# A change to a kernel

A Trainium2 kernel in Tile. Each change is traced through the code before it is run; then its result is given, and at the end why.

## The inputs

From the reference program:

~~~python
D_MODEL = 1024
BATCH = 1
SEQ = 1024
DEPTH = 2
DEC_BATCH = 1
DEC_SEQ = 64
PAST_LEN = 128
CHUNK = 64
N_META = 16
N_MIXERS = 2
N_GDN_LAYERS = (DEPTH + 1) // 2
N_RWKV_LAYERS = DEPTH // 2
EPS = 1e-6
D_FF = -(-8 * D_MODEL // (3 * 256)) * 256
GDN_HEADS = 8
GDN_DK = 128
GDN_DV = 128
GDN_KDIM = GDN_HEADS * GDN_DK
GDN_VDIM = GDN_HEADS * GDN_DV
GDN_QKV = 2 * GDN_KDIM + GDN_VDIM
GDN_IN = GDN_QKV + GDN_VDIM + 2 * GDN_HEADS
CONV_W = 4
RWKV_N = 64
RWKV_HEADS = D_MODEL // RWKV_N
D_DECAY_LORA = max(32, int(round(1.8 * D_MODEL ** 0.5 / 32)) * 32)
D_AAA_LORA = max(32, int(round(1.8 * D_MODEL ** 0.5 / 32)) * 32)
D_GATE_LORA = max(32, int(round(0.6 * D_MODEL ** 0.8 / 32)) * 32)
N_MU = 6
GN_EPS = 64e-5
kernel_name = 'hybrid_gdn_rwkv7_stream_step'
_first_inputs = setup_inputs
_narrow_inputs = setup_inputs
~~~

The reference program's inputs, by name, type and shape:

~~~text
x_prompt: float32 [1, 1024, 1024]
x_sample: float32 [1, 64, 1024]
cache_gdn_conv: float32 [1, 1, 3, 3072]
state_gdn: float32 [1, 1, 8, 128, 128]
cache_rwkv_shift: float32 [1, 1, 1, 1024]
state_rwkv: float32 [1, 1, 16, 64, 64]
meta_tokens: float32 [16, 1024]
norm_mix: float32 [2, 1024]
norm_ffn: float32 [2, 1024]
norm_final: float32 [1024]
gdn_w_in: float32 [1, 1024, 4112]
gdn_conv_w: float32 [1, 4, 3072]
gdn_a_log: float32 [1, 8]
gdn_dt_bias: float32 [1, 8]
gdn_o_norm: float32 [1, 128]
gdn_w_out: float32 [1, 1024, 1024]
rwkv_mu: float32 [1, 6, 1024]
rwkv_w0: float32 [1, 1024]
rwkv_w1: float32 [1, 1024, 64]
rwkv_w2: float32 [1, 64, 1024]
rwkv_a0: float32 [1, 1024]
rwkv_a1: float32 [1, 1024, 64]
rwkv_a2: float32 [1, 64, 1024]
rwkv_g1: float32 [1, 1024, 160]
rwkv_g2: float32 [1, 160, 1024]
rwkv_k_k: float32 [1, 1024]
rwkv_k_a: float32 [1, 1024]
rwkv_r_k: float32 [1, 16, 64]
rwkv_w_r: float32 [1, 1024, 1024]
rwkv_w_k: float32 [1, 1024, 1024]
rwkv_w_v: float32 [1, 1024, 1024]
rwkv_w_o: float32 [1, 1024, 1024]
rwkv_ln_w: float32 [1, 1024]
rwkv_ln_b: float32 [1, 1024]
ffn_w_gate: float32 [2, 1024, 2816]
ffn_w_up: float32 [2, 1024, 2816]
ffn_w_down: float32 [2, 2816, 1024]
~~~

## The kernel

This version passes the check below. Parts that the changes do not touch are left out, as marked.

~~~python
import math
from contextlib import ExitStack
import concourse.bass as bass
import concourse.tile as tile
from concourse import mybir
from concourse.masks import make_identity
from concourse._compat import with_exitstack
F32 = mybir.dt.float32
F32R = mybir.dt.float32r
AF = mybir.ActivationFunctionType
ALU = mybir.AluOpType
PSUM = bass.MemoryType.PSUM
DRAM = bass.MemoryType.DRAM
P = 128
D = 1024
KT = 8
T = 1104
# ... lines 18 to 22 left out
EPS = 1e-6
FULL = [(0, 336), (336, 384), (720, 384)]
# ... lines 25 to 31 stand in the diff
    nc = tc.nc
    ins = dict(zip(_INS, aps))
# ... lines 34 to 36 left out
    def uid(s):
        _n[0] += 1
        return f"{s}{_n[0]}"
    cp = ctx.enter_context(tc.tile_pool(name="cp", bufs=1))
    wp = None
    def set_wp(es, raw, wb):
        nonlocal wp
        wp = es.enter_context(tc.tile_pool(name=uid("wp"), bufs=wb, reuse_waits="tile"))
        rawb[0] = raw
    rawb = [3]
    pp = None
    pb = {}
    def set_ps(es, **bufs):
        nonlocal pp, pb
        pb = bufs
        pp = es.enter_context(tc.tile_pool(name=uid("pp"), bufs=1, space=PSUM, reuse_waits="tile"))
    def psA():
        return pp.tile([P, 512], F32, tag="A", bufs=pb["A"], name=uid("psA"))
    def psB():
        return pp.tile([P, 512], F32, tag="B", bufs=pb["B"], name=uid("psB"))
    def psC():
        return pp.tile([P, 512], F32, tag="C", bufs=pb["C"], name=uid("psC"))
    ident = cp.tile([P, P], F32, name="ident")
# ... lines 60 to 67 left out
    def lnexp_tables():
        nc_pre = tc.keep_in_program_order(nc.scalar.preload_act_table_set("natural_log_exp_and_others"))
        return tc.issue_after(nc_pre.ins)
    def pool(es, name, bufs=1, **kw):
        return es.enter_context(tc.tile_pool(name=uid(name), bufs=bufs, reuse_waits="tile", **kw))
    def split(h, l, src):
        nc.scalar.copy(h, src)
        nc.vector.tensor_tensor(l, src, h.bitcast(F32), ALU.subtract)
    def wunit(src):
        a = src.shape[1] if len(src.shape) == 3 else 1
        raw = wp.tile([P, D], F32, tag="raw", bufs=rawb[0], name=uid("raw"))
        dst = raw.rearrange("p (a b) -> p a b", a=a) if a > 1 else raw
        nc.sync.dma_start(dst, src)
        h = wp.tile([P, KT, P], F32R, tag="wh", name=uid("wh"))
        l = wp.tile([P, KT, P], F32R, tag="wl", name=uid("wl"))
        split(h.rearrange("p a b -> p (a b)"), l.rearrange("p a b -> p (a b)"), raw)
        return h, l
    def colunit(w, c0):
        return wunit(w[:, c0:c0 + P].rearrange("(k p) c -> p k c", p=P))
    def mm3(ps, w, x, ks, n, first=True, last=True):
# ... lines 88 to 95 left out
        set_ps(es, C=1)
        pst = pool(es, "pst")
        st = pst.tile([40, P], F32, name="st")
# ... lines 99 to 101 left out
        ps = psC()
# ... lines 103 to 107 left out
    def load_x(xT, done=()):
# ... lines 109 to 137 left out
        ps = psC()
# ... lines 139 to 203 left out
        c0, n = LIVE[gi]
# ... lines 205 to 229 left out
    def weave(*gens):
        st = [[sum(o), n, q] for n, q, *o in gens]
        while st:
            s = min(st, key=lambda e: e[0] / e[1])
            s[0] += 1
            try:
                next(s[2])
            except StopIteration:
                st.remove(s)
    def upto(n, q):
        for _ in range(n):
            next(q)
            yield
    def then(*gens):
        for q in gens:
            yield from q
    def substitute(tp, a, t, ks):
        for j in range(31):
            m = 31 - j
            for eng, lo, hi, tg in ((nc.vector, 0, min(ks, j + 1), "b32u"), (nc.gpsimd, ks, j + 1, "b32w")):
                if lo < hi:
                    c = hi - lo
                    sz = max((31 - i) * ((min(ks, i + 1) - lo) if lo == 0 else i + 1 - ks) for i in range(31))
                    w = tp.tile([P, sz], F32, tag=tg, bufs=1, name=uid(tg))
                    wv = w[:, :m * c].rearrange("p (i k) -> p i k", k=c)
                    eng.tensor_tensor(wv, a[:, j + 1:, j:j + 1].to_broadcast([P, m, c]),
                                      t[:, j:j + 1, lo:hi].to_broadcast([P, m, c]), ALU.mult)
                    eng.tensor_tensor(t[:, j + 1:, lo:hi], t[:, j + 1:, lo:hi], wv, ALU.subtract)
            if j % 2:
                yield
    def base_inverse(tp, d, beta, res):
        a = tp.tile([P, 32, 32], F32, tag="b32a", bufs=1, name=uid("b32a"))
# ... lines 262 to 264 left out
        t = tp.tile([P, 32, 32], F32, tag="b32t", bufs=1, name=uid("b32t"))
        nc.gpsimd.memset(t, 0.0)
        nc.gpsimd.memset(t.rearrange("p i k -> p (i k)")[:, ::33], 1.0)
        yield from substitute(tp, a, t, KG)
        tt = tp.tile([P, 32, 32], F32, tag="b32b", bufs=1, name=uid("b32tt"))
        nc.vector.transpose(tt.rearrange("p n i -> p i n"), t)
        tn = tp.tile([P, 32, 32], F32, tag="b32a", bufs=1, name=uid("b32tn"))
# ... lines 272 to 277 stand in the diff
        rv = raw.rearrange("p (a b) -> p a b", a=KT)
        nc.vector.memset(raw, 0.0)
        nc.sync.dma_start(rv[:, :, 0:8], w_in[:, 4096:4104].rearrange("(k p) c -> p k c", p=P))
        nc.sync.dma_start(rv[:, :, 32:40], w_in[:, 4104:4112].rearrange("(k p) c -> p k c", p=P))
        wh = wp.tile([P, KT, P], F32R, tag="wh", name=uid("wh"))
        wl = wp.tile([P, KT, P], F32R, tag="wl", name=uid("wl"))
# ... lines 284 to 294 left out
            mk = gc.tile([P, 2, P], F32, name="mk")
# ... lines 296 to 364 left out
                bt = gs.tile([8, 1152], F32, name="bt")
# ... lines 366 to 457 left out
                    at = tp.tile([P, 9, P], F32, tag="at", bufs=3, name=uid("at"))
# ... lines 459 to 539 left out
                        v1 = tp.tile([P, 9, 32], F32, tag="v1", bufs=1, name=uid("v1"))
# ... lines 541 to 694 left out
    def rwkv_consts(rc):
        c = {}
        st = rc.tile([112, P], F32, name="rst")
# ... lines 698 to 713 left out
        prm = rc.tile([P, 112], F32, name="prm")
        ps = psB()
# ... lines 716 to 721 stand in the diff
        nc.sync.dma_start(dx[:, :, c0:c0 + n], xs)
        with lnexp_tables():
            r = rms(tp, xs, n)
        for k in range(KT):
# ... lines 726 to 747 stand in the diff
            ka1 = rp.tile([P, 8], F32, name="ka1")
            o = pc["rwkv_k_a"]
            nc.vector.tensor_scalar(ka1, prm[:, o:o + 8], -1.0, 1.0, ALU.mult, ALU.add)
            bd1 = rp.tile([P, P], F32, name="bd1")
            nc.gpsimd.memset(bd1, 0.0)
            nc.gpsimd.memset(bd1[0:64, 0:64], 1.0)
            nc.gpsimd.memset(bd1[64:128, 64:128], 1.0)
            ev0 = [rp.tile([P, 384], F32, name=f"ev0{i}") for i in range(2)]
            for i in range(2):
# ... lines 757 to 767 stand in the diff
                for k in range(k0, k0 + nk):
                    d = mp.tile([P, 384], F32, tag="md", name=uid("md"))
                    mu = col("rwkv_mu", s * 8 + k)
                    for a, b in segs:
                        if nk == 4 and k % MV == 0:
                            nc.vector.tensor_scalar_mul(d[:, a:b], hnp[:, k, c0 + a:c0 + b], mu)
                        else:
                            nc.scalar.mul(d[:, a:b], hnp[:, k, c0 + a:c0 + b], mu)
                    if m < n:
                        nc.gpsimd.tensor_tensor(d[:, m:m + 1], prm[:, o + k:o + k + 1], mu, ALU.mult)
                    nc.vector.scalar_tensor_tensor(d[:, :n], hnp[:, k, c0 + 1:c0 + 1 + n],
                                                   omu[:, s * 8 + k:s * 8 + k + 1], d[:, :n], ALU.mult, ALU.add)
                    split(h[:, k - k0, :n], l[:, k - k0, :n], d[:, :n])
                return h, l
            def store(ps, n, g, f, name, func=AF.Copy, bias=0.0):
# ... lines 783 to 792 left out
                else:
# ... lines 794 to 797 left out
                        e = mp.tile([P, 384], F32, tag="ev", name=uid("ev"))
                    if func == AF.Copy and f % 2:
                        nc.vector.tensor_copy(e[:, 384 - n:], ps[:, :n])
                    elif func == AF.Copy:
                        nc.scalar.copy(e[:, 384 - n:], ps[:, :n])
# ... lines 803 to 824 stand in the diff
                R = w1.shape[1]
                w1v = w1.rearrange("(k p) c -> p k c", p=P)
                def rep(src, nrep):
                    raw = wp.tile([P, D], F32, tag="raw", bufs=rawb[0], name=uid("raw"))
                    m = src.shape[2]
                    for i in range(nrep):
                        nc.sync.dma_start(raw.rearrange("p (k c) -> p k c", k=KT)[:, :, i * m:(i + 1) * m], src)
                    h = wp.tile([P, KT, P], F32R, tag="wh", name=uid("wh"))
# ... lines 833 to 844 stand in the diff
                        hid.append(lp.tile([P, T], F32R, tag=t, bufs=1, name=uid("hid")))
                    for g, (c0, n) in enumerate(FULL):
                        c = slice(c0, c0 + n)
                        pss = [psA() for _ in us]
# ... lines 849 to 855 left out
                        for ui, ps in enumerate(pss):
# ... lines 857 to 865 left out
                            elif ui == 0:
                                split(hid[0][:, c], hid[1][:, c], t[:, :n])
                            else:
                                hb = hid[2]
# ... lines 870 to 900 stand in the diff
                lp = pool(es2, "rl", 2)
                sv0 = [lp.tile([P, 6, 65], F32, tag=f"sv0{i}", bufs=1, name=f"sv0{i}") for i in range(2)]
                sv1 = [lp.tile([P, 6, 65], F32, tag=f"sv1{i}", bufs=1, name=f"sv1{i}") for i in range(2)]
                for i in range(2):
                    nc.gpsimd.memset(sv0[i], 0.0)
# ... lines 906 to 917 stand in the diff
            sm = tp.tile([P, 6, 65], F32, tag="sm", bufs=1, name="sm")
            nc.gpsimd.memset(sm, 1.0)
            nc.gpsimd.memset(sm[:, :, 0:1], 0.0)
            kk0 = [tp.tile([P, 384], F32, tag=f"kk0{i}", bufs=1, name=f"kk0{i}") for i in range(2)]
# ... lines 922 to 924 left out
            def tmp(tag, shape=None):
                return tp.tile(shape or [P, 384], F32, tag=tag, name=uid(tag))
            def load(tag, k, f, g):
                t = tmp(tag)
                nc.sync.dma_start(t, dr[k][f, :, g * 384:(g + 1) * 384])
                return t
            def c3(t):
                return t.rearrange("p (c t) -> p c t", t=64)
            def post_k(ps, n, g, f):
# ... lines 934 to 950 left out
                pe, pi, pq = tmp("pe"), tmp("pi"), tmp("pq")
# ... lines 952 to 955 left out
                cs = slice(g * 384, (g + 1) * 384)
                nc.sync.dma_start(dr["PQ"][f, :, cs], pq)
                nc.vector.tensor_tensor(pe, kk, pe, ALU.mult)
                nc.sync.dma_start(dr["KR"][0, f, :, cs], pe)
                bh, kh = tmp("bh"), tmp("kh")
                nc.vector.tensor_tensor(bh, A, pi, ALU.mult)
# ... lines 962 to 982 stand in the diff
                ps = psC()
                nc.tensor.transpose(ps[:8, :P], t8, ident)
                o8 = tp.tile([8, P], F32, tag="o8", bufs=1, name=f"o8{i}")
                nc.vector.tensor_copy(o8, ps[:8, :P])
                nc.sync.dma_start(dst[0, 0].rearrange("o (k p) -> (o k) p", p=P), o8)
# ... lines 988 to 1001 stand in the diff
            nc.gpsimd.memset(bd64, 0.0)
# ... lines 1003 to 1139 stand in the diff
                    for r in HR:
                        nc.tensor.matmul(ps[r, ff * 64:ff * 64 + 64], S[r, ff], ident[r, r], start=True, stop=True)
                so = tp.tile([P, 4, 64], F32, tag="so", bufs=1, name=uid("so"))
                nc.scalar.copy(so.rearrange("p f v -> p (f v)"), ps[:, :256])
                nc.sync.dma_start(dst[0, 0, 8 * hf:8 * hf + 8].rearrange("(f q) i j -> (q i) f j", q=2), so)
            def psv():
# ... lines 1146 to 1152 stand in the diff
                    for q, r in enumerate(HR):
                        nc.vector.tensor_copy(W[r, q, 0], Sk[hf][r])
                for cc in range(3):
                    c = 3 * half + cc
# ... lines 1157 to 1186 left out
                    tmp = tp.tile([P, 4, 64], F32, tag="st", name=uid("st"))
# ... lines 1188 to 1197 left out
                    for ff in range(4):
                        for q, r in enumerate(HR):
                            nc.tensor.matmul(py[r, ff], W[r, q, cc, ff], us[ff][1][r, cc], start=False, stop=ff == 3)
# ... lines 1201 to 1206 stand in the diff
                cs = slice(g * 384 + o, (g + 1) * 384)
                for ff in range(4):
                    f = 4 * hf + ff
                    bv = tp.tile([P, 384], F32, tag="lbv", bufs=2, name=uid("lbv"))
# ... lines 1211 to 1232 left out
                for mp in range(4):
                    u = wunit(w_o[512 * hf:512 * hf + 512, 256 * mp:256 * mp + 256].rearrange("(k p) c -> p k c", p=P))
                    wv = [t.rearrange("p (k m) c -> p k m c", m=2) for t in u]
                    for mm in range(2):
                        m = 2 * mp + mm
                        xt = tp.tile([P, 384], F32, tag="xt", bufs=4, name=uid("xt"))
                        nc.sync.dma_start(xt[:, :n], dr["X"][:, m, c0:c0 + n])
                        ps = psC()
                        mm3(ps[:, :n], (wv[0][:, :, mm], wv[1][:, :, mm]), yy, range(4), n)
# ... lines 1242 to 1278 stand in the diff
    dqc = cp.tile([P, 9, 8], F32, name="dqc")
    dp_ = ctx.enter_context(tc.tile_pool(name="dp", bufs=1, space=DRAM))
    dx = dp_.tile([P, KT, T], F32, name="dx")
    if "gdn" in stages:
        dr = {k: dp_.tile([9, P, 8, P], F32, name="d" + k) for k in ("KN", "VB", "KD", "QG", "TT", "QK", "SZ")}
        dr["G"] = dp_.tile([8, 1152], F32, name="dG")
        with ExitStack() as es:
# ... lines 1286 to 1288 left out
            hn, ab, k0 = [], [], []
# ... lines 1290 to 1317 left out
    xs_ = ExitStack()
# ... lines 1319 to 1335 left out
    col, prm, pc = cst
    with ExitStack() as es:
        set_ps(es, A=4, B=3, C=1)
# ... lines 1339 to 1341 left out
        elif "rwkv" in stages:
            np_ = pool(es, "nt2", 2)
            for g in range(3):
                hand_over(np_, xT, g)
# ... lines 1346 to 1352 stand in the diff
        rwkv(xfull, xs_, dx, rs_, rc, col, prm, pc)
    else:
        for c0, n in FULL:
# ... lines 1356 to 1359 left out
        set_ps(es, A=4, B=3, C=1)
        set_wp(es, 3, 3)
        xT = xq.tile([P, KT, T], F32, name="xT2")
        for c0, n in LIVE:
# ... lines 1364 to 1374 left out
_INS = ['x_prompt', 'x_sample', 'cache_gdn_conv', 'state_gdn', 'cache_rwkv_shift', 'state_rwkv', 'meta_tokens',
# ... lines 1376 to 1383 left out
def kernel(**inputs):
# ... lines 1385 to 1391 left out
    for name in _INS:
        a = _np.ascontiguousarray(inputs[name])
        arrays[f"in_{name}_dram"] = a
        args.append(nc.dram_tensor(f"in_{name}_dram", a.shape, _mybir.dt.from_np(a.dtype), kind="ExternalInput").ap())
    for i, (shape, dtype) in enumerate(_OUTS):
        dt = _mybir.dt.from_np(_np.dtype(dtype))
        args.append(nc.dram_tensor(f"out_{i}_dram", shape, dt, kind="ExternalOutput").ap())
# ... lines 1399 to 1402 left out
~~~

## The check

Each version is built for the chip and then run in the instruction-level simulator with its race detector on. The run must end, and the outputs must be finite and agree with the reference within bounds. A version can fail by a data race, a semaphore race, a deadlock, NaN or inf, wrong values, a read of memory that it has not written, or a refusal by the build. The simulator fills memory that was never written with NaN and refuses most reads of bytes that still belong to an earlier tile. Tile gives a tile its slot at its first write; tiles of one tag take their slots in the order in which the code first writes them, while other ready work may be reordered; a deadlock over slots is found when the kernel is built.

## Change 1, to the kernel above

~~~diff
--- before.py
+++ after.py
@@ -25,7 +25,7 @@
 LIVE = [(16, 320), (336, 384), (720, 384)]
 L1, L2, L3, MV = 4, 3, 5, 2
 CH, BU, GR, TA, KS, KG, LT = 32, 24, 4, 16, 4, 8, 12
-IN = 23
+IN, D1, D2, GA = 23, 28, 12, 25
 OP, HO = 8, 2
 @with_exitstack
 def tile_trunk(ctx, tc, *aps, stages=("gdn", "ffn0", "rwkv", "ffn1"), dbg=None):
@@ -272,6 +272,7 @@
         nc.vector.transpose(tn.rearrange("p n k -> p k n"), t.rearrange("p i k -> p k i"))
         res.extend((tt, tn))
         yield
+    HR = (slice(0, 64), slice(64, 128))
     def abunit():
         w_in = ins["gdn_w_in"][0]
         raw = wp.tile([P, D], F32, tag="raw", bufs=rawb[0], name=uid("raw"))
@@ -716,6 +717,36 @@
         nc.tensor.transpose(ps[:, :112], st, ident[:112, :112])
         nc.vector.tensor_copy(prm, ps[:, :112])
         return lambda k, f: prm[:, c[k] + f:c[k] + f + 1], prm, c
+    def rep2(src, nrep):
+        raw = wp.tile([P, D], F32, tag="raw", bufs=rawb[0], name=uid("raw"))
+        m = src.shape[0]
+        for i in range(nrep):
+            nc.sync.dma_start(raw[i * m:(i + 1) * m], src)
+        return raw
+    def gates(tp, dr):
+        w2 = ins["rwkv_g2"][0]
+        hid = []
+        for i in range(3):
+            t = tp.tile([P, T], F32R, tag=f"hg{i}", bufs=1, name=uid("hg"))
+            nc.sync.dma_start(t.bitcast(F32), dr["HG"][i])
+            hid.append(t)
+        raws = [rep2(w2[0:128], 1), rep2(w2[128:160], 4)]
+        h, l, h2 = (tp.tile([P, KT, P], F32R, tag=f"g2{i}", bufs=1, name=uid("g2")) for i in range(3))
+        split(h.rearrange("p a b -> p (a b)"), l.rearrange("p a b -> p (a b)"), raws[0])
+        hf = h2.rearrange("p a b -> p (a b)")
+        nc.scalar.copy(hf, raws[1])
+        nc.vector.tensor_tensor(hf[64:128], raws[1][64:128], hf[64:128].bitcast(F32), ALU.subtract)
+        terms = [(h, hid[0]), (h, hid[1]), (l, hid[0]), (h2, hid[2])]
+        yield
+        for f in range(8):
+            for g, (c0, n) in enumerate(LIVE):
+                ps = psC()
+                for i, (w, x) in enumerate(terms):
+                    nc.tensor.matmul(ps[:, :n], w[:, f], x[:, c0:c0 + n], start=i == 0, stop=i == 3)
+                o = tp.tile([P, 384], F32, tag="go", bufs=2, name=uid("go"))
+                nc.scalar.copy(o[:, :n], ps[:, :n])
+                nc.sync.dma_start(dr["GT"][f, :, (g + 1) * 384 - n:(g + 1) * 384], o[:, :n])
+                yield
     def hand_over(tp, xT, g):
         c0, n = FULL[g]
         xs = xT[:, :, c0:c0 + n]
@@ -726,22 +757,21 @@
             nc.vector.scalar_tensor_tensor(xs[:, k], xs[:, k], g_mix[1][:, k:k + 1], r[:, :n], ALU.mult, ALU.mult)
     def rwkv(hnp, xs_, dx, dr, rc, col, prm, pc):
         dr["A"] = dp_.tile([8, P, 1152], F32, name="rA")
+        dr["HG"] = dp_.tile([3, P, T], F32, name="rHG")
         dr["PQ"] = dp_.tile([8, P, 1152], F32, name="rPQ")
         dr["SW"] = dp_.tile([8, P, 18, 65], F32, name="rSW")
         plb = rc.tile([P, 8, 18], F32, name="plb")
-        with ExitStack() as es:
+        with ExitStack() as esb, ExitStack() as esx:
+            Bx = rwkv_a(hnp, col, prm, pc, plb, dr, esb, esx)
+            xs_.close()
+            with lnexp_tables():
+                rwkv_b(col, plb, dr, Bx)
+    def rwkv_a(hnp, col, prm, pc, plb, dr, esb, esx):
+        C = math.exp(-0.5)
+        with ExitStack() as es0, ExitStack() as es:
+            rp = pool(es0, "ra0")
             set_ps(es, A=5, B=1, C=2)
             set_wp(es, 2, 4)
-            rwkv_a(hnp, col, prm, pc, plb, dr)
-        xs_.close()
-        with ExitStack() as es:
-            set_ps(es, A=3, B=3, C=2)
-            with lnexp_tables():
-                rwkv_b(col, plb, dr)
-    def rwkv_a(hnp, col, prm, pc, plb, dr):
-        C = math.exp(-0.5)
-        with ExitStack() as es:
-            rp = pool(es, "ra0")
             omu = rp.tile([P, 48], F32, name="omu")
             o = pc["rwkv_mu"]
             nc.vector.tensor_scalar(omu, prm[:, o:o + 48], -1.0, 1.0, ALU.mult, ALU.add)
@@ -757,11 +787,14 @@
                 nc.gpsimd.memset(ev0[i][:, 0:48], 0.0)
             mp = pool(es, "rm", 2)
             cnt = [0, 0, 0]
-            def mix(s, g, tg, k0=0, nk=KT):
+            def mix(s, g, tg, k0=0, nk=KT, over=False):
                 tp, tag, w = tg
                 c0, n = FULL[g]
                 h = tp.tile([P, nk, w or n], F32R, tag=tag + "h", bufs=KT // nk, name=uid("mxh"))
-                l = tp.tile([P, nk, w or n], F32R, tag=tag + "l", bufs=KT // nk, name=uid("mxl"))
+                if over:
+                    l = hnp[:, :, c0 + 1:c0 + 1 + n].bitcast(F32R)
+                else:
+                    l = tp.tile([P, nk, w or n], F32R, tag=tag + "l", bufs=KT // nk, name=uid("mxl"))
                 m = SPL - c0
                 segs = [(0, n)] if m >= n else [(0, m), (m + 1, n)]
                 o = pc["cache_rwkv_shift"]
@@ -803,22 +836,22 @@
                     else:
                         nc.scalar.activation(e[:, 384 - n:], ps[:, :n], func, bias=bias)
                     nc.sync.dma_start(dr[name][f, :, g * 384:(g + 1) * 384], e)
-            def dense(s, w, post):
+            def dense(s, w, post, gs=(0, 1, 2), over=False):
                 m = [None] * 3
                 def prep(g):
-                    m[g] = mix(s, g, (mp, f"mx{g}", 0))
+                    m[g] = mix(s, g, (mp, f"mx{g}", 0), over=over)
                 for fs in [(0, 1, 2), (3,), (4,), (5,), (6, 7)]:
                     us = [colunit(w, f * P) for f in fs]
                     if fs[0] == 0:
-                        prep(0)
-                    for g in range(3):
+                        prep(gs[0])
+                    for gi, g in enumerate(gs):
                         n = FULL[g][1]
                         for f, u in zip(fs, us):
                             ps = psA()
                             mm3(ps[:, :n], u, m[g], range(KT), n)
                             post(ps, n, g, f)
-                            if f == 0 and g < 2:
-                                prep(g + 1)
+                            if f == 0 and gi < 2:
+                                prep(gs[gi + 1])
                             yield
             def lora(lp, tags, s, w1, w2, name, func, func2, bias):
                 hid = []
@@ -833,12 +866,6 @@
                     l = wp.tile([P, KT, P], F32R, tag="wl", name=uid("wl"))
                     split(h.rearrange("p a b -> p (a b)"), l.rearrange("p a b -> p (a b)"), raw)
                     return h, l
-                def rep2(src, nrep):
-                    raw = wp.tile([P, D], F32, tag="raw", bufs=rawb[0], name=uid("raw"))
-                    m = src.shape[0]
-                    for i in range(nrep):
-                        nc.sync.dma_start(raw[i * m:(i + 1) * m], src)
-                    return raw
                 def stage1():
                     us = [rep(w1v, 2)] if R == 64 else [rep(w1v[:, :, 0:128], 1), rep(w1v[:, :, 128:160], 4)]
                     for t in tags:
@@ -870,31 +897,24 @@
                                 nc.scalar.copy(hb[:, c], t[:, :n])
                                 for r in (32, 96):
                                     nc.vector.tensor_tensor(hb[r:r + 32, c], t[r:r + 32, :n], hb[r:r + 32, c].bitcast(F32), ALU.subtract)
+                        if R > 64:
+                            for i in range(3):
+                                nc.sync.dma_start(dr["HG"][i, :, c], hid[i][:, c].bitcast(F32))
                         yield
                 def stage2():
-                    if R == 64:
-                        raw = rep2(w2, 2)
-                        h = wp.tile([P, KT, P], F32R, tag="wh", name=uid("wh"))
-                        l = wp.tile([P, KT, P], F32R, tag="wl", name=uid("wl"))
-                        split(h.rearrange("p a b -> p (a b)"), l.rearrange("p a b -> p (a b)"), raw)
-                        terms = [(h, hid[0]), (l, hid[0])]
-                    else:
-                        h, l = wunit(w2[0:128])
-                        raw = rep2(w2[128:160], 4)
-                        h2 = wp.tile([P, KT, P], F32R, tag="wh", name=uid("wh"))
-                        hf = h2.rearrange("p a b -> p (a b)")
-                        nc.scalar.copy(hf, raw)
-                        nc.vector.tensor_tensor(hf[64:128], raw[64:128], hf[64:128].bitcast(F32), ALU.subtract)
-                        terms = [(h, hid[0]), (h, hid[1]), (l, hid[0]), (h2, hid[2])]
+                    raw = rep2(w2, 2)
+                    h = wp.tile([P, KT, P], F32R, tag="wh", name=uid("wh"))
+                    l = wp.tile([P, KT, P], F32R, tag="wl", name=uid("wl"))
+                    split(h.rearrange("p a b -> p (a b)"), l.rearrange("p a b -> p (a b)"), raw)
                     for f in range(8):
                         for g, (c0, n) in enumerate(FULL):
                             ps = psA()
-                            for i, (w, x) in enumerate(terms):
-                                nc.tensor.matmul(ps[:, :n], w[:, f], x[:, c0:c0 + n], start=i == 0, stop=i == len(terms) - 1)
-                            store(ps, n, g, f, name, func2, col(bias, f) if bias else 0.0)
+                            nc.tensor.matmul(ps[:, :n], h[:, f], hid[0][:, c0:c0 + n], start=True, stop=False)
+                            nc.tensor.matmul(ps[:, :n], l[:, f], hid[0][:, c0:c0 + n], start=False, stop=True)
+                            store(ps, n, g, f, name, func2, col(bias, f))
                         yield
                 return stage1(), stage2()
-            d = dense(3, ins["rwkv_w_v"][0], lambda ps, n, g, f: store(ps, n, g, f, "V"))
+            d = dense(0, ins["rwkv_w_r"][0], lambda ps, n, g, f: store(ps, n, g, f, "R"))
             for _ in range(9):
                 next(d)
             with ExitStack() as es2:
@@ -906,12 +926,11 @@
                     nc.gpsimd.memset(sv1[i], 0.0)
                 w1, w2 = lora(lp, ("hid0",), 1, ins["rwkv_w1"][0], ins["rwkv_w2"][0], "SW", AF.Tanh, AF.Sigmoid, "rwkv_w0")
                 a1, a2 = lora(lp, ("hid1",), 4, ins["rwkv_a1"][0], ins["rwkv_a2"][0], "A", AF.Copy, AF.Sigmoid, "rwkv_a0")
-                g1, g2 = lora(lp, ("hid0", "hid2", "hid3"), 5, ins["rwkv_g1"][0], ins["rwkv_g2"][0], "GT", AF.Sigmoid,
+                g1, _ = lora(lp, ("hid0", "hid2", "hid3"), 5, ins["rwkv_g1"][0], ins["rwkv_g2"][0], "GT", AF.Sigmoid,
                               AF.Copy, None)
                 weave((6, w1), (L1, upto(L1, d)))
                 weave((8, w2), (6, a1), (L2, upto(L2, d)))
-                weave((8, a2), (6, g1), (9 - L1 - L2, upto(9 - L1 - L2, d)))
-                weave((8, g2), (L3, upto(L3, d)))
+                weave((8, a2), (6, g1), (L3, upto(L3, d)))
             for _ in d:
                 pass
             tp = pool(es, "rk", 2)
@@ -962,21 +981,6 @@
                 nc.sync.dma_start(dr["BK"][0, f, :, cs], bh)
                 nc.vector.tensor_tensor(kh, k2, pi, ALU.mult)
                 nc.sync.dma_start(dr["BK"][1, f, :, cs], kh)
-            def post_r(ps, n, g, f):
-                o = 384 - n
-                cs = slice(g * 384, (g + 1) * 384)
-                pq, kh, V = load("pq", "PQ", f, g), tmp("kh"), load("l0", "V", f, g)
-                nc.sync.dma_start(kh, dr["BK"][1, f, :, cs])
-                rt = kk0[f % 2] if g == 0 else tmp("kk")
-                nc.vector.tensor_tensor(rt[:, o:], ps[:, :n], pq[:, o:], ALU.mult)
-                nc.sync.dma_start(dr["KR"][1, f, :, cs], rt)
-                rb = tmp("k2")
-                nc.vector.scalar_tensor_tensor(rb, rt, col("rwkv_r_k", f), kh, ALU.mult, ALU.mult)
-                pn = psC()
-                nc.tensor.matmul(pn[:, :384], bd1, rb, start=True, stop=True)
-                bv = tmp("bh")
-                nc.vector.tensor_tensor(bv, pn[:, :384], V, ALU.mult)
-                nc.sync.dma_start(dr["BV"][f, :, cs], bv)
             for i, (dst, c) in enumerate(((p_shift, SPL), (s_shift, T))):
                 t8 = tp.tile([P, 8], F32, tag="t8", bufs=1, name=f"t8{i}")
                 nc.vector.tensor_copy(t8, hnp[:, :, c])
@@ -988,14 +992,174 @@
             with lnexp_tables():
                 for _ in dense(2, ins["rwkv_w_k"][0], post_k):
                     pass
-                for _ in dense(0, ins["rwkv_w_r"][0], post_r):
-                    pass
-    def rwkv_b(col, plb, dr):
-        HR = (slice(0, 64), slice(64, 128))
+            es.close()
+            set_ps(esb, A=3, B=3, C=2)
+            Bx = batches(dr, pool(esx, "rx", 2, side="right"))
+            with ExitStack() as es:
+                set_wp(es, 2, 3)
+                mp = pool(es, "rm3", 2)
+                def post_v(ps, n, g, f):
+                    o = 384 - n
+                    cs = slice(g * 384, (g + 1) * 384)
+                    pq, kh, rt = (mp.tile([P, 384], F32, tag=t, name=uid(t)) for t in ("pq", "kh", "rt"))
+                    nc.sync.dma_start(pq, dr["PQ"][f, :, cs])
+                    nc.sync.dma_start(kh, dr["BK"][1, f, :, cs])
+                    nc.sync.dma_start(rt, dr["R"][f, :, cs])
+                    nc.vector.tensor_tensor(rt, rt, pq, ALU.mult)
+                    nc.sync.dma_start(dr["KR"][1, f, :, cs], rt)
+                    nc.vector.scalar_tensor_tensor(kh, rt, col("rwkv_r_k", f), kh, ALU.mult, ALU.mult)
+                    pn = psC()
+                    nc.tensor.matmul(pn[:, :384], bd1, kh, start=True, stop=True)
+                    e = ev0[f % 2] if g == 0 else mp.tile([P, 384], F32, tag="ev", name=uid("ev"))
+                    nc.scalar.copy(e[:, o:], ps[:, :n])
+                    nc.sync.dma_start(dr["V"][f, :, cs], e)
+                    nc.vector.tensor_tensor(pq, pn[:, :384], e, ALU.mult)
+                    nc.sync.dma_start(dr["BV"][f, :, cs], pq)
+                d = dense(3, ins["rwkv_w_v"][0], post_v, (2, 1, 0), True)
+                weave((12, upto(12, d)), (D1, then(Bx.grams(0), Bx.inverse(0))))
+                weave((12, d), (D2, Bx.build(0, 0)))
+            return Bx
+    class batches:
+        def __init__(self, dr, tp):
+            self.tp, self.ty, self.b = tp, None, {}
+            self.dr = dr
+            mk = self.mk = self.one([P, 2, 64], "rmk")
+            nc.gpsimd.memset(mk, 1.0)
+            for r in HR:
+                for i, op in enumerate((ALU.is_gt, ALU.is_ge)):
+                    nc.gpsimd.affine_select(mk[r, i], mk[r, i], pattern=[[1, 64]], compare_op=op, fill=0.0,
+                                            base=0, channel_multiplier=-1)
+            self.mkb = mk.unsqueeze(1).to_broadcast([P, 3, 2, 64])
+            self.dp = self.one([P, 32, 32], "rdp")
+            nc.gpsimd.memset(self.dp[:, 24:32], 0.0)
+            self.ttf = [self.one([P, 24, 64], "ttf0")]
+            nc.gpsimd.memset(self.ttf[0], 0.0)
+        def one(self, shape, name):
+            return self.tp.tile(shape, F32, tag=name, bufs=1, name=name)
+        def second(self, tp):
+            self.ty = tp
+            self.ttf.append(tp.tile([P, 24, 64], F32, tag="ttf1", bufs=1, name="ttf1"))
+            nc.gpsimd.memset(self.ttf[1], 0.0)
+        def at(self, i):
+            return self.b.setdefault(i, {"W": [None, None], "u": [[], []], "y": [None, None]})
+        def grams(self, i):
+            g, hf, B, tp = i // 2, i % 2, self.at(i), self.tp
+            at = B["at"] = (self.ty if i % 2 else tp).tile([P, 24, 64], F32, tag=f"at{i % 2}", bufs=1, name=uid("at"))
+            cs = slice(g * 384, g * 384 + 384)
+            for ff in range(4):
+                f = 4 * hf + ff
+                b1 = tp.tile([P, 384], F32, tag="b1", bufs=1, name=uid("b1"))
+                k1 = tp.tile([P, 384], F32, tag="k1", bufs=1, name=uid("k1"))
+                nc.sync.dma_start(b1, self.dr["BK"][0, f, :, cs])
+                nc.sync.dma_start(k1, self.dr["KR"][0, f, :, cs])
+                ps = psB()
+                for j in range(6):
+                    c = slice(64 * j, 64 * j + 64)
+                    for r in HR:
+                        nc.tensor.matmul(ps[r, c], b1[r, c], k1[r, c], start=True, stop=True)
+                nc.scalar.copy(at[:, 6 * ff:6 * ff + 6], ps[:, :384].rearrange("p (c t) -> p c t", t=64))
+                yield
+        def build(self, i, half):
+            g, hf, B, tp, mk, mkb = i // 2, i % 2, self.at(i), self.tp, self.mk, self.mkb
+            z = (2 * i + half) % 3
+            tz = self.ty if z else tp
+            cs = slice(g * 384 + 192 * half, g * 384 + 192 * half + 192)
+            W = B["W"][half] = tz.tile([P, 2, 3, 4, 64], F32, tag=f"W{z}", bufs=1, name=uid("W"))
+            for ff in range(4):
+                f = 4 * hf + ff
+                kb = tz.tile([P, 2, 2, 192], F32, tag=f"kb{z}", bufs=4, name=uid("kb"))
+                mb = tz.tile([P, 3, 64], F32, tag=f"mb{z}", bufs=4, name=uid("mb"))
+                bt = tz.tile([P, 3, 128], F32, tag=f"bt{z}", bufs=4, name=uid("bt"))
+                B["u"][half].append((kb, mb, bt))
+                bk = tp.tile([P, 3, 2, 64], F32, tag="bk", bufs=3, name=uid("bk"))
+                V = tp.tile([P, 192], F32, tag="V", bufs=2, name=uid("V"))
+                for q, r in enumerate(HR):
+                    for a in range(2):
+                        nc.sync.dma_start(bk[r, :, a ^ q], self.dr["BK"][a, f, r, cs].rearrange("p (c t) -> p c t", t=64))
+                for q, r in enumerate(HR):
+                    nc.sync.dma_start(kb[r, q], self.dr["KR"][:, f, r, cs].rearrange("a p c -> p a c"))
+                nc.sync.dma_start(V, self.dr["V"][f, :, cs])
+                pt = [psB(), psB()]
+                pg = [p[:, :384].rearrange("p (c a t) -> p c a t", a=2, t=64) for p in pt]
+                for j in range(3):
+                    c = slice(64 * j, 64 * j + 64)
+                    for q, r in enumerate(HR):
+                        nc.tensor.matmul(pg[q][r, j, 1], bk[r, j, q], kb[r, q, 1, c], start=True, stop=True)
+                    for q, r in enumerate(HR):
+                        nc.tensor.matmul(pg[q][HR[1 - q], j], bk[r, j, 1 - q], kb[r, q, :, c], start=True, stop=True)
+                for q, r in enumerate(HR):
+                    o = HR[1 - q]
+                    nc.vector.tensor_tensor(mb[r], pg[q][r, :, 1], mk[r, 1:2].to_broadcast([64, 3, 64]), ALU.mult)
+                    nc.vector.tensor_tensor(kb[o, q].rearrange("p a (c t) -> p c a t", t=64), pg[q][o], mkb[o], ALU.mult)
+                yield
+                pt = psB()
+                v = pt[:, :384].rearrange("p (c n) -> p c n", n=128)
+                for j in range(3):
+                    for a in range(2):
+                        nc.tensor.matmul(v[HR[a], j], bk[:, j, a], ident, start=True, stop=True)
+                nc.scalar.copy(bt, v)
+                yield
+                ps = psB()
+                for j in range(3):
+                    c = slice(64 * j, 64 * j + 64)
+                    for q, r in enumerate(HR):
+                        nc.tensor.matmul(ps[HR[1 - q], c], V[:, c], ident[:, r], start=True, stop=True)
+                for q in range(2):
+                    o = HR[1 - q]
+                    nc.scalar.copy(W[o, q, :, ff], ps[o, :192].rearrange("p (c t) -> p c t", t=64))
+                yield
+        def inverse(self, i):
+            B, tp, dp = self.at(i), self.tp, self.dp
+            ttf, at = self.ttf[i % 2], B["at"]
+            for b in range(4):
+                r = slice(32 * b, 32 * b + 32)
+                o = 32 * (b % 2)
+                (nc.scalar.copy if b % 2 else nc.vector.tensor_copy)(dp[r, 0:24], at[r, :, o:o + 32])
+            yield
+            a = tp.tile([P, 32, 32], F32, tag="b32a", bufs=1, name=uid("b32a"))
+            nc.vector.transpose(a.rearrange("p i j -> p (i j)"), dp.rearrange("p n i -> p i n"))
+            t = tp.tile([P, 32, 32], F32, tag="b32t", bufs=1, name=uid("b32t"))
+            nc.gpsimd.memset(t, 0.0)
+            nc.gpsimd.memset(t.rearrange("p i k -> p (i k)")[:, ::33], 1.0)
+            yield from substitute(tp, a, t, KS)
+            tt = tp.tile([P, 32, 32], F32, tag="b32b", bufs=1, name=uid("b32tt"))
+            nc.vector.transpose(tt.rearrange("p n i -> p i n"), t)
+            yield
+            tn = tp.tile([P, 32, 32], F32, tag="b32a", bufs=1, name=uid("b32tn"))
+            nc.vector.transpose(tn.rearrange("p n k -> p k n"), t.rearrange("p i k -> p k i"))
+            yield
+            for b in range(4):
+                r = slice(32 * b, 32 * b + 32)
+                o = 32 * (b % 2)
+                (nc.scalar.copy if b % 2 else nc.vector.tensor_copy)(ttf[r, :, o:o + 32], tt[r, 0:24])
+            for nb in range(2):
+                ps = psB()
+                pv = ps[:, :384].rearrange("p (w c) -> p w c", c=32)
+                for j in range(12):
+                    n = 12 * nb + j
+                    for r in (0, 64):
+                        nc.tensor.matmul(pv[r + 32:r + 64, j], at[r:r + 32, n, 32:64], tn[r:r + 32, n],
+                                         start=True, stop=True)
+                v1 = tp.tile([P, 12, 32], F32, tag="v1", bufs=1, name=uid("v1"))
+                for r in (32, 96):
+                    nc.scalar.copy(v1[r:r + 32], pv[r:r + 32])
+                yield
+                ps = psB()
+                pv = ps[:, :384].rearrange("p (w c) -> p w c", c=32)
+                for j in range(12):
+                    n = 12 * nb + j
+                    for r in (0, 64):
+                        nc.tensor.matmul(pv[r:r + 32, j], v1[r + 32:r + 64, j], tt[r + 32:r + 64, n],
+                                         start=True, stop=True)
+                for r in (0, 64):
+                    nc.scalar.mul(ttf[r:r + 32, 12 * nb:12 * nb + 12, 32:64], pv[r:r + 32], -1.0)
+                yield
+    def rwkv_b(col, plb, dr, Bx):
         w_o = ins["rwkv_w_o"][0]
         with ExitStack() as es:
             set_wp(es, 2, 1)
             tp = pool(es, "rb", 2)
+            Bx.second(tp)
             def one(shape, name):
                 return tp.tile(shape, F32, tag=name, bufs=1, name=name)
             bd64, cen = one([P, P], "bd64"), one([P, P], "cen")
@@ -1003,137 +1167,19 @@
             nc.gpsimd.memset(bd64[0:64, 0:64], 1.0 / 64)
             nc.gpsimd.memset(bd64[64:128, 64:128], 1.0 / 64)
             nc.vector.tensor_tensor(cen, ident, bd64, ALU.subtract)
-            mk = one([P, 2, 64], "rmk")
-            nc.gpsimd.memset(mk, 1.0)
-            for r in HR:
-                for i, op in enumerate((ALU.is_gt, ALU.is_ge)):
-                    nc.gpsimd.affine_select(mk[r, i], mk[r, i], pattern=[[1, 64]], compare_op=op, fill=0.0,
-                                            base=0, channel_multiplier=-1)
-            mkb = mk.unsqueeze(1).to_broadcast([P, 3, 2, 64])
             gne = one([P, 1], "gne")
             nc.vector.memset(gne, 64e-5)
-            ttfs = [one([P, 24, 64], f"ttf{i}") for i in range(2)]
-            dp = one([P, 32, 32], "rdp")
             Sk = [one([P, 4, 64], f"Sk{i}") for i in range(2)]
             for i in range(2):
-                nc.gpsimd.memset(ttfs[i], 0.0)
                 nc.gpsimd.memset(Sk[i], 0.0)
-            nc.gpsimd.memset(dp[:, 24:32], 0.0)
             ss = one([P, 8, 64], "ss")
-            sst = tp.tile([P, 8, 64], F32, tag="b32a", bufs=1, name="sst")
+            sst = Bx.tp.tile([P, 8, 64], F32, tag="b32a", bufs=1, name="sst")
             nc.sync.dma_start(sst, ins["state_rwkv"][0, 0].rearrange("(f q) i j -> (q i) f j", q=2))
             ps = psB()
             for f in range(8):
                 for r in HR:
                     nc.tensor.matmul(ps[r, f * 64:f * 64 + 64], sst[r, f], ident[r, r], start=True, stop=True)
             nc.scalar.copy(ss.rearrange("p f v -> p (f v)"), ps)
-            def grams(g, hf, B):
-                at = B["at"] = tp.tile([P, 24, 64], F32, tag="at", name=uid("at"))
-                cs = slice(g * 384, g * 384 + 384)
-                for ff in range(4):
-                    f = 4 * hf + ff
-                    b1 = tp.tile([P, 384], F32, tag="b1", bufs=1, name=uid("b1"))
-                    k1 = tp.tile([P, 384], F32, tag="k1", bufs=1, name=uid("k1"))
-                    nc.sync.dma_start(b1, dr["BK"][0, f, :, cs])
-                    nc.sync.dma_start(k1, dr["KR"][0, f, :, cs])
-                    ps = psB()
-                    for i in range(6):
-                        c = slice(64 * i, 64 * i + 64)
-                        for r in HR:
-                            nc.tensor.matmul(ps[r, c], b1[r, c], k1[r, c], start=True, stop=True)
-                    nc.scalar.copy(at[:, 6 * ff:6 * ff + 6], ps[:, :384].rearrange("p (c t) -> p c t", t=64))
-                    yield
-            def build(g, hf, half, B):
-                cs = slice(g * 384 + 192 * half, g * 384 + 192 * half + 192)
-                W = B["W"][half] = tp.tile([P, 2, 3, 4, 64], F32, tag="W", bufs=3, name=uid("W"))
-                for ff in range(4):
-                    f = 4 * hf + ff
-                    kb = tp.tile([P, 2, 2, 192], F32, tag="kb", bufs=12, name=uid("kb"))
-                    mb = tp.tile([P, 3, 64], F32, tag="mb", bufs=12, name=uid("mb"))
-                    bt = tp.tile([P, 3, 128], F32, tag="bt", bufs=12, name=uid("bt"))
-                    B["u"][half].append((kb, mb, bt))
-                    bk = tp.tile([P, 3, 2, 64], F32, tag="bk", bufs=3, name=uid("bk"))
-                    V = tp.tile([P, 192], F32, tag="V", bufs=2, name=uid("V"))
-                    for q, r in enumerate(HR):
-                        for a in range(2):
-                            nc.sync.dma_start(bk[r, :, a ^ q], dr["BK"][a, f, r, cs].rearrange("p (c t) -> p c t", t=64))
-                    for q, r in enumerate(HR):
-                        nc.sync.dma_start(kb[r, q], dr["KR"][:, f, r, cs].rearrange("a p c -> p a c"))
-                    nc.sync.dma_start(V, dr["V"][f, :, cs])
-                    pt = [psB(), psB()]
-                    pg = [p[:, :384].rearrange("p (c a t) -> p c a t", a=2, t=64) for p in pt]
-                    for i in range(3):
-                        c = slice(64 * i, 64 * i + 64)
-                        for q, r in enumerate(HR):
-                            nc.tensor.matmul(pg[q][r, i, 1], bk[r, i, q], kb[r, q, 1, c], start=True, stop=True)
-                        for q, r in enumerate(HR):
-                            nc.tensor.matmul(pg[q][HR[1 - q], i], bk[r, i, 1 - q], kb[r, q, :, c], start=True, stop=True)
-                    for q, r in enumerate(HR):
-                        o = HR[1 - q]
-                        nc.vector.tensor_tensor(mb[r], pg[q][r, :, 1], mk[r, 1:2].to_broadcast([64, 3, 64]), ALU.mult)
-                        nc.vector.tensor_tensor(kb[o, q].rearrange("p a (c t) -> p c a t", t=64), pg[q][o], mkb[o], ALU.mult)
-                    yield
-                    pt = psB()
-                    v = pt[:, :384].rearrange("p (c n) -> p c n", n=128)
-                    for i in range(3):
-                        for a in range(2):
-                            nc.tensor.matmul(v[HR[a], i], bk[:, i, a], ident, start=True, stop=True)
-                    nc.scalar.copy(bt, v)
-                    yield
-                    ps = psB()
-                    for i in range(3):
-                        c = slice(64 * i, 64 * i + 64)
-                        for q, r in enumerate(HR):
-                            nc.tensor.matmul(ps[HR[1 - q], c], V[:, c], ident[:, r], start=True, stop=True)
-                    for q in range(2):
-                        o = HR[1 - q]
-                        nc.scalar.copy(W[o, q, :, ff], ps[o, :192].rearrange("p (c t) -> p c t", t=64))
-                    yield
-            def inverse(i, B):
-                ttf, at = ttfs[i % 2], B["at"]
-                for b in range(4):
-                    r = slice(32 * b, 32 * b + 32)
-                    o = 32 * (b % 2)
-                    (nc.scalar.copy if b % 2 else nc.vector.tensor_copy)(dp[r, 0:24], at[r, :, o:o + 32])
-                yield
-                a = tp.tile([P, 32, 32], F32, tag="b32a", bufs=1, name=uid("b32a"))
-                nc.vector.transpose(a.rearrange("p i j -> p (i j)"), dp.rearrange("p n i -> p i n"))
-                t = tp.tile([P, 32, 32], F32, tag="b32t", bufs=1, name=uid("b32t"))
-                nc.gpsimd.memset(t, 0.0)
-                nc.gpsimd.memset(t.rearrange("p i k -> p (i k)")[:, ::33], 1.0)
-                yield from substitute(tp, a, t, KS)
-                tt = tp.tile([P, 32, 32], F32, tag="b32b", bufs=1, name=uid("b32tt"))
-                nc.vector.transpose(tt.rearrange("p n i -> p i n"), t)
-                yield
-                tn = tp.tile([P, 32, 32], F32, tag="b32a", bufs=1, name=uid("b32tn"))
-                nc.vector.transpose(tn.rearrange("p n k -> p k n"), t.rearrange("p i k -> p k i"))
-                yield
-                for b in range(4):
-                    r = slice(32 * b, 32 * b + 32)
-                    o = 32 * (b % 2)
-                    (nc.scalar.copy if b % 2 else nc.vector.tensor_copy)(ttf[r, :, o:o + 32], tt[r, 0:24])
-                for nb in range(2):
-                    ps = psB()
-                    pv = ps[:, :384].rearrange("p (w c) -> p w c", c=32)
-                    for i in range(12):
-                        n = 12 * nb + i
-                        for r in (0, 64):
-                            nc.tensor.matmul(pv[r + 32:r + 64, i], at[r:r + 32, n, 32:64], tn[r:r + 32, n],
-                                             start=True, stop=True)
-                    v1 = tp.tile([P, 12, 32], F32, tag="v1", bufs=1, name=uid("v1"))
-                    for r in (32, 96):
-                        nc.scalar.copy(v1[r:r + 32], pv[r:r + 32])
-                    yield
-                    ps = psB()
-                    pv = ps[:, :384].rearrange("p (w c) -> p w c", c=32)
-                    for i in range(12):
-                        n = 12 * nb + i
-                        for r in (0, 64):
-                            nc.tensor.matmul(pv[r:r + 32, i], v1[r + 32:r + 64, i], tt[r + 32:r + 64, n],
-                                             start=True, stop=True)
-                    for r in (0, 64):
-                        nc.scalar.mul(ttf[r:r + 32, 12 * nb:12 * nb + 12, 32:64], pv[r:r + 32], -1.0)
-                    yield
             def put_state(S, hf, dst):
                 ps = psA()
                 for ff in range(4):
@@ -1146,7 +1192,7 @@
                 return psA()[:, :256].rearrange("p (f v) -> p f v", v=64)
             def chain(i, g, hf, B, half):
                 ysb = B["y"][half] = tp.tile([P, 4, 3, 64], F32, tag="ysb", bufs=3, name=uid("ysb"))
-                ttf = ttfs[i % 2]
+                ttf = Bx.ttf[i % 2]
                 W = B["W"][half]
                 us = B["u"][half]
                 if half == 0:
@@ -1201,6 +1247,7 @@
                     nc.scalar.copy(ysb[:, :, cc], py)
                     yield
             def tail(g, hf, B):
+                tp = tpt[0]
                 yy = [tp.tile([P, 4, 384], F32R, tag=t, bufs=1, name=uid(t)) for t in ("yh", "yl")]
                 n = LIVE[g][1]
                 o = 384 - n
@@ -1242,37 +1289,28 @@
                         nc.vector.tensor_tensor(xt[:, :n], xt[:, :n], ps[:, :n], ALU.add)
                         nc.sync.dma_start(dr["X"][:, m, c0:c0 + n], xt[:, :n])
                         yield
-            def then(*gens):
-                for q in gens:
-                    yield from q
-            def weave(*gens):
-                st = [[0, n, q] for n, q in gens]
-                while st:
-                    s = min(st, key=lambda e: e[0] / e[1])
-                    s[0] += 1
-                    try:
-                        next(s[2])
-                    except StopIteration:
-                        st.remove(s)
-            def batch():
-                return {"W": [None, None], "u": [[], []], "y": [None, None]}
             seq = [(g, hf) for g in range(3) for hf in range(2)]
-            Bs = [batch() for _ in seq]
-            def build2(i):
-                return then(build(*seq[i], 0, Bs[i]), build(*seq[i], 1, Bs[i]))
-            weave((4, grams(*seq[0], Bs[0])))
-            weave((24, build2(0)), (23, inverse(0, Bs[0])), (4, grams(*seq[1], Bs[1])))
-            done = None
+            tpt = []
             for i, (g, hf) in enumerate(seq):
-                gens = [(CH, then(chain(i, g, hf, Bs[i], 0), chain(i, g, hf, Bs[i], 1)))]
-                if i < 5:
-                    gens += [(BU, build2(i + 1)), (IN, inverse(i + 1, Bs[i + 1]))]
+                Bi = Bx.at(i)
+                gens = [(CH, then(chain(i, g, hf, Bi, 0), chain(i, g, hf, Bi, 1)))]
+                if i == 0:
+                    gens += [(BU + BU // 2, then(Bx.build(0, 1), Bx.build(1, 0), Bx.build(1, 1))),
+                             (IN + 4, then(Bx.grams(1), Bx.inverse(1)))]
+                elif i < 5:
+                    gens += [(BU, then(Bx.build(i + 1, 0), Bx.build(i + 1, 1))), (IN, Bx.inverse(i + 1))]
                 if i < 4:
-                    gens.append((GR, grams(*seq[i + 2], Bs[i + 2])))
-                if done:
+                    gens.append((GR, Bx.grams(i + 2)))
+                if i == 0:
+                    es2 = ExitStack()
+                    gens.append((GA, gates(pool(es2, "rg", 2), dr)))
+                else:
                     gens.append((TA, done))
                 weave(*gens)
-                done = tail(g, hf, Bs[i])
+                if i == 0:
+                    es2.close()
+                    tpt.append(pool(es, "rt", 2))
+                done = tail(g, hf, Bi)
             for _ in done:
                 pass
     gkeep = cp.tile([P, 81], F32, name="gkeep")
@@ -1346,7 +1384,7 @@
     if dbg and "x" in dbg:
         nc.sync.dma_start(dbg["x"], xT)
     if "rwkv" in stages:
-        rs_ = {k: dp_.tile([8, P, 1152], F32, name="r" + k) for k in ("V", "GT", "BV")}
+        rs_ = {k: dp_.tile([8, P, 1152], F32, name="r" + k) for k in ("V", "GT", "BV", "R")}
         for k in ("KR", "BK"):
             rs_[k] = dp_.tile([2, 8, P, 1152], F32, name="r" + k)
         rs_["X"] = dx
~~~

### Trace

1. Hunks in order.
 - Constants D1=28, D2=12, GA=25. `HR` moves to the outer function.
 - `rep2`, moved out of `lora`, and the new `gates` use tags raw, hg0-2, g20-2 and go, plus psC and DRAM HG/GT.
 - `rwkv` gets stacks esb and esx. `rwkv_a` gets es0 (ra0) and es (wp 2/4, PSUM 5/1/2), then PSUM 3/3/2.
 - `mix(over=True)` puts `l` in hnp. `dense` takes a group order.
 - `lora` loses the R=160 stage 2, and stage 1 stores HG.
 - The first dense is now R. The four weaves become three, with `(L3, upto(L3, d))` moved beside a2 and g1.
 - post_r is removed and post_v added. Grams, inverse and build become class `batches`, in pool rx on the right and partly in `rwkv_b`'s pool rb, with tags per z.
 - `rwkv_b`: the first batch weaves three builds and gates; the rt pool replaces rg. DRAM "R" is added.

2. In-place `l`. Does a later group read overwritten columns of hnp? Group 2 (c0=720) reads 720..1104 and writes 721..1104. Group 1 reads 336..720 and writes 337..720. Group 0 reads 0..336. With `gs=(2, 1, 0)`, column 720 is read by prep(2) before prep(1) writes it, and likewise column 336. Within one k, `split` is the last statement, after both reads. The shift outputs read `hnp[:, :, c]` earlier in the code. Closed by the order (2, 1, 0).

3. Late binding. `mix` and `prep` use `mp`, which post_v's block rebinds to rm3, so they follow the open pool. omu, bd1 and ev0 sit in ra0 on es0, which outlives `es.close()`. PSUM sums to 5+1+2=8, then 3+3+2=8 banks.

4. post_v. For g=0, o=48. `e` is ev0, whose first 48 columns are zeroed. R comes through `store`, which sends the full 384 columns; its g=0 branch is partly left out. PQ is stored whole by post_k. `rt*pq` over 384 columns has a writer for each operand, assuming that branch uses ev0 for R as ev0's setup suggests.

5. Build data. `upto(12, d)` covers f 0,1,2 (9 steps) and f 3 (3 steps), all groups. Then `Bx.build(0, 0)` reads f 0..3 of group 0: V and KR[1] are already written.

6. Rotation of z: (0,0)=0, (0,1)=1, (1,0)=2, (1,1)=0. build(1,1) starts after 24 of 36 steps, fraction 0.67; the chain's half 0 should end near 0.5 of 32, though its yields are partly left out. For i≥1, build(i+1,1) takes the slot of (i,0), as the three-slot W tag did. The kb, mb and bt tags have 4 slots per z for 4 ff. No fault seen.

7. gates. HG columns are written per group by three DMAs and read whole later through the DRAM tile. raw has 2 slots for the two `rep2`. The steps are 1+24=25=GA. hid[0] is high, hid[1] low and hid[2] the hb mixture, matching `terms`. The DMA uses F32 bitcasts on both sides, so it casts nothing, which the Trainium skill requires of HWDGE. Its page does not say whether a float32r matmul accepts bytes brought by DMA.

8. Weight slots in the early weaves, with `set_wp(es, 2, 4)`: wh and wl have 4 slots each. Dense runs 9 steps for f 0-2; 10-12 are f3, 13-15 f4, 16-18 f5, and 19-24 f6 and f7 together. L1=4 takes 10-13 and L2=3 takes 14-16.
 - Weave 1 holds w1 (1) + dense (1).
 - Weave 2 holds w2 (1) + a1 (1) + dense (1). Both fit.

9. Third weave, before: `9 - L1 - L2` = 2, so steps 17 and 18 end f5 exactly. It held a2 (1) + g1 (2, `rep(w1v[:, :, 0:128], 1), rep(w1v[:, :, 128:160], 4)`) + f5 (1) = 4. The fourth weave then had g2 (2 wh) with f6 and f7, again 4.

10. Third weave, after: L3=5 takes 17-21, so step 19 runs `us = [colunit(w, f * P) for f in fs]` for (6, 7) inside this weave. Possible holders: a2, two of g1, f6, f7 = 5 for 4 slots. Are a2 and g1 finished by then? Weave by fractions of 8, 6 and 5:
 - a2 1/8, g1 1/6, d 1/5 (step 17).
 - a2 2/8, g1 2/6, d 2/5 (step 18, f5's last).
 - a2 3/8, g1 3/6, a2 4/8.
 - d 3/5: step 19, which writes the units f6 and f7 and multiplies f6 for g=0.
 - a2 5/8, g1 4/6.
 - d 4/5: step 20, f7 for g=0.
 At step 19 a2 has done f 0..3 of 8, so its unit is still needed. g1 has done three steps.

11. How many steps does g1 take? One yield per group is printed at the loop's end; lines 849-855 are left out. `mix` has the half-K form (`k0`, `nk`, two buffers), and the weight 6 equals two steps for each of 3 groups. The other weights follow step counts (8 for stage 2, 4 for grams, 25 for gates). On six steps, four are done before step 20, and the last group's matmuls follow it. With only three steps g1 would have finished before step 19 and its units would free; the printed weight speaks against that.

12. Can the fifth unit get a slot? f5's slot goes to f6. f7 waits for a2, a g1 unit or f6.
 - a2's unit is read until its f=7, and each later f needs a new `psA()`.
 - g1's units need `pss = [psA() for _ in us]` for the last group.
 - f6 needs groups 1 and 2, at steps 21 and 23.
 All those psA tiles but a2's for f=4 come after step 20's psA in the code. Tiles of one tag are first written in code order, so they wait for step 20's matmul, which reads f7. f7 waits for one of the four units to be released. Five psA banks do not help, since the block is on order and not on count. The cycle closes.

13. Space. Phase A's printed sum is about 187 KiB: rx 68816 + hnp 35360 + wp 32768 + rm3 50688 + ra0 3808 bytes. cp and rc are partly left out, so the total cannot be formed; nothing shows an overflow of 208 KiB. Freeing rx after `xs_.close()` is safe if xs_ lies on the left, which is not printed.

14. Weighing. The in-place `l` over hnp is closed by the reversed group order, and data order in the build is closed by `upto(12, d)`. What remains is the third weave: five weight units against four slots, with a psA order that stops any of the four from being released. It depends on six steps in g1's stage 1, which the weight supports. The forecast is a deadlock over slots, found when the kernel is built.

Verdict before the run: it deadlocks (chance of passing: 35 in 100).

### Result

The version deadlocked.

~~~text
DeadlockException: Deadlock detected!
Tile wh2751_17065 (needed by I-17067, InstTensorCopy from kernel.py::74) is waiting for a slot of tag 'wh' of pool 'wp2491' (bufs=4); all of that tag's slots are held by wh2688_16757, wh2696_16780, wh2699_16789, wh2748_17059.
Tile raw2813_17519 (needed by I-17520, InstDMACopy from kernel.py::80) is waiting for a slot of tag 'raw' of pool 'wp2491' (bufs=2); all of that tag's slots are held by raw2750_17063, raw2810_17513.
If the tiles on a line above must be live at the same time, raise bufs= for their tag or give some of them another tag.
  line 1437, in kernel: with _tile.TileContext(nc) as tc:
~~~

## Trying a fix

Steps 10 to 12 found it. The `wh` holders, in name order, match a2's unit wh2688, g1's wh2696 and wh2699 and f6's wh2748; wh2751 is f7. That is five units for `bufs=4`, from `L3` = 5; dense can stop after step 18.

~~~diff
--- before.py
+++ after.py
@@ -24,5 +24,5 @@
 FULL = [(0, 336), (336, 384), (720, 384)]
 LIVE = [(16, 320), (336, 384), (720, 384)]
-L1, L2, L3, MV = 4, 3, 5, 2
+L1, L2, L3, MV = 4, 3, 2, 2
 CH, BU, GR, TA, KS, KG, LT = 32, 24, 4, 16, 4, 8, 12
 IN, D1, D2, GA = 23, 28, 12, 25
~~~

With `L3` = 2 the weave takes steps 17 and 18, so it holds f5, a2 and two g1 units: four for four slots. The units of f6 and f7 are written after a2 and g1 end in the code. No pool grows. The deadlock may have hidden a refusal of float32r tiles filled by DMA in `gates`, or a deadlock in the first batch; these remain the main risk. Chance of passing: 77 in 100.

The patched version was refused by the build.

~~~text
DOES NOT COMPILE: [INTERNAL_ERROR] [NCC_INLA001] Unhandled exception with message: === BIR verification failed ===
Reason: Instruction output is consumed by FP32r matmult I-19182 but is not rounded to FP32r
Instruction: I-7538
Opcode: TensorTensor
Instruction Source: (TensorTensor: I-7538)Source Kernel "kernel:"File "kernel.py",line 694
Output index: 0
Argument AP:
Access Pattern: [[8840,128],[1,336]]
Offset: 1
Memory Location: {xT_7142}@SB<0,19936>(128x35360)#Internal DebugInfo: <xT_7142||[128, 8, 1105]>
[cut]
~~~

### A second try, on top of the first

The slot deadlock is gone; a refusal that it hid now shows. The float32r matmult I-19182 has an operand in `xT_7142`, [128, 8, 1105], and I-7538 writes 336 columns of that tile from offset 1 without rounding. Line 694 is left out, so it is likely the float32 writer of group 0. The tile has the shape of `hnp`, and only `l = hnp[...].bitcast(F32R)`, added by the change, feeds it to such matmults. `split` later overwrites the columns, yet the verifier still counts the earlier writer. A repair can stop float32r reads of `hnp`; separate `l` tiles would cost 35328 bytes. The product with `l` can be plain float32. `gates` may have the same slip: DMA fills its float32r tiles through `t.bitcast(F32)`, with no rounding writer. The message is cut, so it may not list this.

~~~diff
--- before.py
+++ after.py
@@ -729,5 +729,8 @@
         for i in range(3):
             t = tp.tile([P, T], F32R, tag=f"hg{i}", bufs=1, name=uid("hg"))
-            nc.sync.dma_start(t.bitcast(F32), dr["HG"][i])
+            for c in (0, T // 2):
+                raw = wp.tile([P, D], F32, tag="raw", bufs=rawb[0], name=uid("raw"))
+                nc.sync.dma_start(raw[:, :T // 2], dr["HG"][i, :, c:c + T // 2])
+                nc.scalar.copy(t[:, c:c + T // 2], raw[:, :T // 2])
             hid.append(t)
         raws = [rep2(w2[0:128], 1), rep2(w2[128:160], 4)]
@@ -793,5 +796,5 @@
                 h = tp.tile([P, nk, w or n], F32R, tag=tag + "h", bufs=KT // nk, name=uid("mxh"))
                 if over:
-                    l = hnp[:, :, c0 + 1:c0 + 1 + n].bitcast(F32R)
+                    l = hnp[:, :, c0 + 1:c0 + 1 + n]
                 else:
                     l = tp.tile([P, nk, w or n], F32R, tag=tag + "l", bufs=KT // nk, name=uid("mxl"))
@@ -849,5 +852,12 @@
                         for f, u in zip(fs, us):
                             ps = psA()
-                            mm3(ps[:, :n], u, m[g], range(KT), n)
+                            if over:
+                                xh, xl = m[g]
+                                for k in range(KT):
+                                    nc.tensor.matmul(ps[:, :n], u[0][:, k], xh[:, k, :n], start=k == 0, stop=False)
+                                    nc.tensor.matmul(ps[:, :n], u[1][:, k], xh[:, k, :n], start=False, stop=False)
+                                    nc.tensor.matmul(ps[:, :n], u[0][:, k].bitcast(F32), xl[:, k, :n], start=False, stop=k == KT - 1)
+                            else:
+                                mm3(ps[:, :n], u, m[g], range(KT), n)
                             post(ps, n, g, f)
                             if f == 0 and gi < 2:
~~~

No float32r matmult reads `hnp`, and each `hg` tile now has `nc.scalar.copy` as its writer, whose float32r output rounds values that were already rounded. The six staging tiles of 552 columns fit `raw` and are consumed one by one, so no pool grows. New risks are the mixing of float32 and float32r matmults in one accumulation group, and the value of the weight's float32 view. Later checks, on races and values, have not yet been reached. Chance of passing: 77 in 100.

The patched version passed the check.

The run confirms that both faults are gone for the check: the slot cycle and the float32r refusal. The patched version was not run on a chip. It gives up the overlap of dense steps 19 to 21 with a2 and g1. In-place `l` stays, as a float32 product. The staging in `gates` was not tested alone, so it is not proven that it was needed.

## Why change 1 failed

Slots: the deciding rule, from the code and the first message, is that `set_wp(es, 2, 4)` gives four `wh` slots, and that tiles of one tag are first written in code order, in PSUM as well. Before the change the third weave gave dense `9 - L1 - L2` = 2 steps, ending with f5. Units f6 and f7 were then woven with g2's two units, which makes four.

Rounding: the rule, as the build's message puts it for the TensorTensor I-7538, is that an output which a float32r matmult consumes has to be rounded to float32r; whether it holds for every kind of writer, a DMA among them, is not shown here. A later rounded write through `bitcast(F32R)` did not excuse the earlier float32 writer of the same tile. Before the change `mix` always put `l` in its own F32R tile, written by `split`, so no float32 instruction wrote to that tile. In the product with `l`, the patch reads both `l` and the weight's high part as float32. That `l` is the operand which the message means is inferred from the tile's shape and name, since `mm3` and line 694 are left out.

On a chip. The build stops while the instructions are being ordered, so no program exists and nothing reaches a chip.

The trace in hindsight. The forecast of a slot deadlock was right, by the right cause: steps 10 and 12 decided it. Step 11 rested on left-out lines for g1's six steps; the message confirms that g1's units were still held.

Step 2 closed the in-place `l` by data order, and the pass of the patched version agrees. It did not ask which float32 writers share the tile with a float32r operand, and that was the fault behind the deadlock. Step 14 went too far in the same way when it called the in-place `l` closed and left only the third weave. Step 7's doubt about float32r bytes brought by DMA stays undecided, because the last patch changed that load together with the in-place `l`. Step 13's doubts about space and the order of `xs_` are closed by the pass.

To carry over. When a woven generator is given more steps, find which step loads new tagged units, and count every unit still held by its partners there against `bufs`. Then check whether the holders' remaining PSUM tiles come after the waiting unit's first matmul. When a float32 tile is reused as a float32r operand, check every writer of the tile, not only the last one.
